# A change to a kernel

A Trainium2 kernel in raw Bass. Each change is traced through the code before it is run; then its result is given, and at the end why.

## The inputs

From the reference program:

~~~python
D_MODEL = 2048
BATCH = 1
SEQ = 256
DEPTH = 1
CHUNK = 64
EPS = 1e-6
S5_GROUPS = 32
S5_GROUP_DIM = 16
S5_WIDTH = S5_GROUPS * S5_GROUP_DIM
S5_STATE = 64
S5_DT_MIN = 1e-3
S5_DT_MAX = 1e-1
HG_HEADS = 6
HG_DK = 128
HG_DV = 128
HG_KEY_WIDTH = HG_HEADS * HG_DK
HG_WIDTH = HG_HEADS * HG_DV
ML_HEADS = 4
ML_DH = 192
ML_WIDTH = ML_HEADS * ML_DH
ML_CONV = 4
MIX_WIDTH = S5_WIDTH + HG_WIDTH + ML_WIDTH
N_BRANCH = 3
FFN_DIM = 5632
FFN_CONV = 3
IN_WIDTHS = (S5_WIDTH,
             HG_KEY_WIDTH, HG_KEY_WIDTH,
             HG_WIDTH, HG_WIDTH,
             ML_WIDTH, ML_WIDTH, ML_WIDTH,
             ML_HEADS, ML_HEADS,
             N_BRANCH * D_MODEL)
IN_TOTAL = 12040
_first_inputs = first_inputs
_narrow_inputs = first_inputs
MLA_HEADS = 8
Q_LORA = 512
KV_LORA = 512
QK_NOPE = 128
QK_ROPE = 64
V_DIM = 128
ROPE_THETA = 10000.0
Q_BLOCK = 128
DIL_HEADS = 8
DIL_DIM = 128
DIL_PATTERNS = ((128, 1), (512, 4), (2048, 16))
DIL_BLOCK = 64
N_BRANCH_2 = 2
def setup_inputs(seed=0):
    out = dict(first_inputs(seed))
    for name, value in second_inputs(seed + 1).items():
        if name != "x":
            out[name + "_2"] = value
    return out
def setup_inputs(seed=0):
    import zlib
    import numpy as np
    out = dict(_drawn_inputs(seed))
    spreads = {}
    factors = {'g_mix_2': 8.0,
     'b_gate_2': 8.0,
     'g_cq_2': 8.0,
     'w_uq_2': 8.0,
     'g_ckv_2': 8.0,
     'w_ukv_2': 6.286,
     'g_q_nope_2': 8.0,
     'g_q_rope_2': 8.0,
     'g_k_nope_2': 8.0,
     'g_k_rope_2': 8.0,
     'g_q_dil_2': 64.0,
     'g_k_dil_2': 64.0,
     'w_o_mla_2': 6.285,
     'g_ffn_2': 29.765}
    for name, (base, spread) in spreads.items():
        noise = np.random.default_rng([zlib.crc32(name.encode()), seed]).standard_normal(out[name].shape)
        drawn = base * np.exp(spread * noise) if base else spread * noise
        out[name] = __import__('jax').numpy.asarray(drawn.astype(out[name].dtype))
    for name, factor in factors.items():
        out[name] = (out[name] * factor).astype(out[name].dtype)
    return out
~~~

## The kernel

This version passes the check below. Parts that the changes do not touch are left out, as marked.

~~~python
from contextlib import ExitStack
import numpy as np
import concourse.bass as bass
from concourse import mybir
F32 = mybir.dt.float32
R32 = mybir.dt.float32r
I32 = mybir.dt.int32
ALU = mybir.AluOpType
ACT = mybir.ActivationFunctionType
AX = mybir.AxisListType
P = 128
T = 256
TB = T // P
D = 2048
KT = D // P
# ... lines 16 to 61 left out
class Count:
# ... lines 63 to 66 left out
    def value(self):
        if self.i is None or self.per == 0:
            return self.base + self.k
        return self.i * self.per + (self.base + self.k)
# ... lines 71 to 75 left out
class Units:
    def __init__(self, landed, rounded, lowered, consumed, drained):
        self.pos = 0
        self.landed, self.rounded, self.lowered, self.consumed, self.drained = (
            [Count(s) for s in sems] for sems in (landed, rounded, lowered, consumed, drained))
    def next(self, drained=True, split=False):
# ... lines 82 to 84 left out
        before, free = self.consumed[s].value(), self.drained[s].value()
# ... lines 86 to 91 left out
        return s, self.landed[s].value(), before, self.consumed[s].value(), free
# ... lines 93 to 102 left out
    def skip(self, n, drained=True, split=False):
# ... lines 104 to 113 left out
    def all_drained(self):
        return [(c.sem, c.value()) for c in self.drained]
def build(nc, t, out):
    with ExitStack() as ctx:
        def sb(name, shape, dt=F32):
            return ctx.enter_context(nc.sbuf_tensor(name, shape, dt))
        def alias(name, base, shape, at=0, more=0):
            return nc.alloc_sbuf_tensor_at(name, shape, R32, offset=base + at * T * 4 + more)
        ring = sb("ring", [P, RING, UNIT])
        ring_base = nc.sbuf_base - RING * UNIT * 4
        xT = sb("xT", [P, KT, T])
        hT = sb("hT", [P, KT, T])
        hT_base = nc.sbuf_base - KT * T * 4
        vec = sb("vec", [P, VCOLS])
        cst = sb("cst", [P, 3, P])
        pick = sb("pick", [P, 3, 2 * HEADS - 1])
        w_if = sb("w_if", [P, KT, 32 + ML])
        ones = sb("ones", [P, P])
        acol = sb("acol", [P, TB, ML])
        lb = sb("lb", [P, 4, HG])
        s5c = sb("s5c", [P, 16, S5_STATES])
        s5p = sb("s5p", [P, S5_STEPS, 2, S5_STATES])
        small = sb("small", [P, 2, 8])
        xms = sb("xms", [P, T])
        xrs = sb("xrs", [P, T])
        xtmp = sb("xtmp", [P, T])
        sb("arena_pad", [P, -nc.sbuf_base % 128 // 4])
        ARENA = nc.sbuf_bytes_remaining // 4 // 16 * 16
        arena = sb("arena", [P, ARENA])
        arena_base = nc.sbuf_base - ARENA * 4
        def tiles(at, n):
            assert at + n * T <= ARENA, (at + n * T, ARENA)
            return arena[:, at:at + n * T].rearrange("p (k t) -> p k t", t=T)
        w_low = alias("w_low", ring_base, [P, RING, UNIT])
        w_high = alias("w_high", arena_base, [P, RING, UNIT], 94, W_SHIFT)
        mix_high, mix_low = (alias(f"mix_{n}", arena_base, [P, KT, T], a) for n, a in (("high", 46), ("low", 62)))
        in2_early = alias("in2_early", hT_base, [P, 8, 2, T])
        in2_mid = alias("in2_mid", arena_base, [P, 3, 2, T], 88)
        in2_next = alias("in2_next", arena_base, [P, 1, 2, T], 127)
        in2_late = alias("in2_late", arena_base, [P, KT - LATE, 2, T], 44)
# ... lines 154 to 161 stand in the diff
        up_early, up_late = alias("up_early", hT_base, [P, 8, 2, T]), alias("up_late", arena_base, [P, 8, 2, T], 78)
        ups = [part[:, k] for part in (up_early, up_late) for k in range(8)]
        acts_both = alias("acts_both", arena_base, [P, 2, FF_TILES, T], 0)
        acts_low, acts_high = acts_both[:, 0], acts_both[:, 1]
        MT = tiles(0, M_TILES)
        VN = arena[:, 34 * T:46 * T].rearrange("p (b h c) -> p b h c", b=TB, c=P)
        G = tiles(46 * T, 48)
        W = 94 * T
        CA, QH, KH = tiles(78 * T, 6), tiles(W + 6 * T, 6), tiles(W + 12 * T, 6)
        rows = arena[0:ML, W + 18 * T:W + 24 * T].rearrange("p (k t) -> p k t", t=T)
        MB, TH = tiles(W + 24 * T, 4), tiles(W + 28 * T, 4)
        PM = arena[:, 78 * T:84 * T].rearrange("p (h c) -> p h c", h=ML)
        HH, MSQ = CA, QH
        HK, HPR, HX1 = tiles(W, 6), tiles(W + 6 * T, 6), tiles(W + 12 * T, 6)
        HX0, HF, HQ = MT[:, CX0:CX0 + 6], MT[:, F0:F0 + 6], MT[:, Q0:Q0 + 6]
        PD = tiles(W + 18 * T, 6)
        PO = arena[:, W + 24 * T:W + 27 * T].rearrange("p (h c) -> p h c", h=HG)
        hmask = arena[:, W + 33 * T:W + 37 * T].bitcast(I32).rearrange("p (l c) -> p l c", l=8)
        HO, HSQ = HX1, HX0
        SR = tiles(W, S5_STATES)
        SI = tiles(OG0 * T, S5_STATES)
        turn_c, turn_s = tiles(W + 16 * T, 4), tiles(W + 20 * T, 4)
        tmp_r, tmp_i = tiles(W + 24 * T, 4), tiles(W + 28 * T, 4)
        GA = tiles(W + 33 * T, 4)
        powers = arena[:, 90 * T:94 * T].rearrange("p (j n a) -> p j n a", j=4, a=S5_SIDE)
        ACTS = tiles(0, FF_TILES)
        cv = tiles(127 * T, 4)
        sum2, square2 = arena[:, 129 * T:130 * T], arena[:, 130 * T:131 * T]
        final_rs, mix2_rs = arena[:, 52 * T:53 * T], arena[:, 53 * T:54 * T]
        P2 = tiles(0, 26)
        VD = arena[:, 26 * T:34 * T].rearrange("p (b h c) -> p b h c", b=TB, c=P)
        G2 = tiles(34 * T, 32)
        QN, QR, KN = tiles(66 * T, 8), tiles(74 * T, 4), tiles(78 * T, 8)
        VM = arena[:, 86 * T:94 * T].rearrange("p (b h c) -> p b h c", b=TB, c=P)
        LSQ, LMS, LRS = tiles(78 * T, 4), tiles(82 * T, 1), tiles(83 * T, 1)
        SQ, MS, RS = tiles(94 * T, 8), tiles(102 * T, 8), tiles(110 * T, 8)
        band = tiles(118 * T, 6)
        CQ, CKV, KR = P2[:, 0:4], P2[:, 4:8], P2[:, 8:10]
        QD, KD = P2[:, 10:18], P2[:, 18:26]
        OA = P2[:, 0:8]
# ... lines 202 to 204 left out
        bank = [ctx.enter_context(nc.psum_tensor(f"bank{i}", [P, 2, T], F32)) for i in range(8)]
# ... lines 206 to 212 left out
        drained = [sem(f"bank_drained{s}") for s in range(RING)]
# ... lines 214 to 220 left out
        dve_chain, act_chain = sem("dve_chain"), sem("act_chain")
        norm_squared, norm_summed = sem("norm_squared"), sem("norm_summed")
        norm_mean, norm_rooted, norm_done = sem("norm_mean"), sem("norm_rooted"), sem("norm_done")
# ... lines 224 to 270 left out
        squares = [xrs, xtmp]
        X_NORM = dict(src=xT, ms=xms, rs=xrs, groups=[None], n=D)
# ... lines 273 to 294 left out
        def _(sp):
            units = Units(landed, rounded, lowered, consumed, drained)
            gains = VAT["mix_norm"] + KT
            def load_x(g):
                sp.dma_start(xT[:, 4 * g:4 * g + 4], t["xT"][:, 4 * g:4 * g + 4]).then_inc(x_landed[g], 16)
# ... lines 300 to 363 left out
            for a, b in stores:
# ... lines 365 to 367 left out
                sp.dma_start(out[:, a:b], xT[:, a:b]).then_inc(x_stored, 16)
            sp.wait_ge(x_stored, 16 * len(stores))
        @block.tensor
        def _(pe):
# ... lines 372 to 375 left out
            norm = [0]
# ... lines 377 to 388 left out
            def unit_split(body, bank_used=True):
                s, _, _, _, free = units.next(split=True)
                pe.wait_ge(lowered[s], units.lowered[s].value())
                if bank_used and (not isinstance(free, int) or free > 0):
                    pe.wait_ge(drained[s], free)
                body(s).then_inc(consumed[s], 1)
            def rounds(n, body):
                with pe.Fori(0, n) as i:
                    units.enter(i)
                    for j in range(RING):
                        unit(body)
                units.leave(n)
            def rounds_split(n, body):
                with pe.Fori(0, n) as i:
                    units.enter(i, split=1)
                    for j in range(RING):
                        unit_split(body)
                units.leave(n)
            def mm3(o, s, c, high, low, first, last):
                c = slice(c * P, (c + 1) * P)
                mm(o, w_high[:, s, c], high, first, False)
                mm(o, w_high[:, s, c], low, False, False)
                return mm(o, w_low[:, s, c], high, False, last)
            def each(x):
                return [x[:, k] for k in range(KT)]
            def project_pairs(pairs, waits=None):
                def body(s):
                    for k in range(KT):
                        if waits:
                            waits(k)
                        c = slice(k * P, (k + 1) * P)
                        mm(bank[s][:], w_high[:, s, c], pairs[k], k == 0, False)
                        last = mm(bank[s][:, 0], w_low[:, s, c], pairs[k][:, 0], False, k == KT - 1)
                    return last
                return body
            def project_split(high, low, waits=None, at=0):
                def body(s):
                    for k in range(KT):
                        if waits:
                            waits(k)
                        last = mm3(bank[at + s][:, 0], s, k, high[k], low[k], k == 0, k == KT - 1)
# ... lines 430 to 444 stand in the diff
                return last
            def tokens(odd, high, low):
                banks = units.token_banks(odd)
                for s in banks:
                    pe.wait_ge(drained[s], units.drained[s].value())
                for q, kept in enumerate(units.token_flags(odd)):
                    s, _, _, _, _ = units.next(kept, True)
                    pe.wait_ge(lowered[s], units.lowered[s].value())
                    for b in range(TB):
                        o, tok = bank_row[banks[b]], slice(b * P, (b + 1) * P)
                        for j in range(4):
                            k, c = 4 * q + j, slice(512 * j, 512 * (j + 1))
                            mm(o, high[k][:, tok], w_high[:, s, c], k == 0, False)
                            mm(o, high[k][:, tok], w_low[:, s, c], False, False)
                            last = mm(o, low[k][:, tok], w_high[:, s, c], False, k == KT - 1)
                    last.then_inc(consumed[s], 1)
            def drained_all():
                for s, n in units.all_drained():
                    pe.wait_ge(s, n)
            raws = [0]
            def raw_unit(project, second=False):
                n = raws[0]
                raws[0] += 1
                def waits(k):
                    pe.wait_ge(raw_lowered, KT * n + k + 1)
                unit_split(project(waits))
                pe.wait_ge(raw_summed, (KT - 1) * raws[0])
                mm(bank[4][:, 0], ones[:], xms[:]).then_inc(norm_summed, 1)
                norm[0] += 1
                if second:
                    pe.wait_ge(raw_summed2, KT - 1)
                    mm(bank[5][:, 0], ones[:], sum2).then_inc(norm_summed, 1)
                    norm[0] += 1
            other_sums = [0]
            def sum_squares():
                n = NORMS[norm[0]]
                norm[0] += 1
                other_sums[0] += 1
                pe.wait_ge(norm_squared, other_sums[0])
# ... lines 484 to 494 left out
            def spread_rows():
                rows_ = NORMS[norm[0] - 1]["rows"]
                casts[0] += 1
                pe.wait_ge(norm_rows, casts[0])
                for h in range(rows_):
                    last = mm(bank[4 + h // 2][:, h % 2], spread(h, rows_), xrs[0:rows_])
                last.then_inc(norm_spread, 1)
            def rows_back():
                pe.wait_ge(norm_done, norm[0])
            def banks_back():
                pe.wait_ge(norm_mean, norm[0])
            def turn_factor():
                for b in range(TB):
                    c = slice(b * ML, (b + 1) * ML)
                    last = mm(bank[RING + 1][:, 1, c], xrs[0:ML, b * P:(b + 1) * P], ident[0:ML, 0:ML])
                last.then_inc(factor_turned, 1)
            def down(m):
                pe.wait_ge(acts_lowered, SPLIT_UP * (m + 1))
                with pe.Fori(0, 8) as i:
# ... lines 514 to 516 left out
                    for b in range(2):
                        pe.wait_ge(down_drained[b], down_free[b].value())
                        down_free[b].add()
                        for q in range(4):
                            s, _, _, _, _ = units.next(False, split=True)
                            pe.wait_ge(lowered[s], units.lowered[s].value())
# ... lines 523 to 535 left out
            mix_highs, mix_lows = each(mix_high), each(mix_low)
            unit_split(project_split(mix_highs, mix_lows, lambda k: pe.wait_ge(start_lowered, k + 1), at=RING))
            for j in range(1, RING):
                unit_split(project_split(mix_highs, mix_lows, at=RING))
                if j == 2:
                    norm[0] += 1
# ... lines 542 to 546 left out
            for j in range(RING):
                unit_split(project_split(mix_highs, mix_lows), bank_used=False)
            unit_split(project_split(mix_highs, mix_lows))
            pe.wait_ge(cst_landed, 48)
            pe.wait_ge(norm_done, 1)
            turn_factor()
            unit_split(project_split(mix_highs, mix_lows))
            for g in range(3):
                tokens(g % 2 == 1, mix_highs, mix_lows)
            rounds_split(6, project_split(mix_highs, mix_lows))
# ... lines 557 to 648 left out
            pe.wait_ge(norm_done, 3)
# ... lines 650 to 658 left out
                        last = mm(bank[4 + n][:, part], ring[r, s, c:c + P], MT[r, U0 + f])
                        if part:
                            last.then_inc(consumed[s] if f % 2 and n == 3 else s5_fed, 1)
                unit(project)
            rounds(4, project)
            unit(project)
            unit(project)
            s = take()
            for f in range(S5_TILES):
                pe.wait_ge(s5_states, f + 1)
                for part, st in enumerate((SR, SI)):
                    for n in range(4):
                        c = (S5_STATES * part + 4 * f + n) * S5_ROWS
                        o = bank[4 + f][S5_ROWS * n:S5_ROWS * (n + 1), part]
                        last = mm(o, ring[:, s, c:c + S5_ROWS], st[:, 4 * f + n])
            last.then_inc(consumed[s], 1)
            unit(project)
            pe.wait_ge(s5_gelu, 1)
            s = take()
            for f in range(S5_TILES):
                for k in range(S5_TILES):
                    c = (f * S5_TILES + k) * P
                    last = mm(bank[4 + f // 2][:, f % 2], ring[:, s, c:c + P], GA[:, k], k == 0, k == 3)
            last.then_inc(consumed[s], 1)
            unit(project)
            y = [(u_high[:, k], y_low[:, U0 + k]) for k in range(4)]
            for m, at in enumerate((Q0, O0)):
                y += [(y_high[:, 6 * m + k], y_low[:, at + k]) for k in range(6)]
            def branches(first):
                def body(s):
                    for o, lo, hi in ((bank[s][:, 1], 4, 10), (bank[RING + s][:, 0], 10, 16), (bank[s][:, 0], 0, 4)):
                        if first:
                            pe.wait_ge(y_lowered, 3 if lo == 0 else 2)
                            pe.wait_ge(s5_gate, 1)
                        for k in range(lo, hi):
                            last = mm3(o, s, k, *y[k], k == lo, k == hi - 1)
                    return last
                return body
            unit_split(branches(True))
# ... lines 698 to 704 stand in the diff
                unit_split(project_pairs(ups))
            rounds_split(21, project_pairs(ups))
# ... lines 707 to 719 stand in the diff
            banks_back()
            sum_squares()
            banks_back()
            def latent(src):
                def body(s):
                    for o in range(4):
                        for k in range(4):
                            c = (o * 4 + k) * P
                            last = mm(bank[s if o < 2 else 4 + s][:, o % 2], ring[:, s, c:c + P], src[:, k],
                                      k == 0, k == 3)
                    return last
                return body
            def latent_tokens(s):
                for b in range(TB):
                    for k in range(4):
                        last = mm(bank_row[s + 4 * b], CKV[:, k, b * P:(b + 1) * P],
                                  ring[:, s, k * 512:(k + 1) * 512], k == 0, k == 3)
                return last
            pe.wait_ge(norm_done, 7)
            for j in range(3):
                unit(latent(CQ))
            pe.wait_ge(norm_done, 8)
            for j in range(2):
                unit(latent(CKV))
            for j in range(2):
                unit(latent_tokens)
            drained_all()
            pe.wait_ge(h_normed, 2 * KT)
            unit(project)
            for j in range(6):
                sum_squares()
                unit(project)
                if j in (0, 4):
                    banks_back()
                else:
                    spread_rows()
                if j < 5:
                    unit(project)
                if j not in (0, 4):
                    rows_back()
            pe.wait_ge(norm_done, 14)
# ... lines 761 to 769 left out
                        last = mm(bank[4 + h % 2][:, b], QR[r, 2 + h // 4, c], KR[r, 1], False, True)
                    else:
                        last = mm(bank[4 + h % 2][:, b], QD[:, h - HEADS, c], KD[:, h - HEADS])
                last.then_inc(at_scored, 1)
            def output(h):
                pe.wait_ge(at_pt, h + 1)
                if h:
                    pe.wait_ge(at_kept, h)
                for b in range(TB):
                    last = mm(bank[7][:, 0], (VM if h < HEADS else VD)[:, b, h % HEADS], PS[h % 2][:, b],
                              b == 0, b == TB - 1)
                last.then_inc(at_out, 1)
            scores(0)
            for h in range(2 * HEADS):
                if h + 1 < 2 * HEADS:
                    scores(h + 1)
                if h:
                    output(h - 1)
                for _ in range(gates_beside(h)):
                    unit(project)
                pe.wait_ge(at_p, h + 1)
                if h:
                    pe.wait_ge(at_pt, h)
                for b in range(TB):
                    for c in range(TB):
                        last = nc.tensor.transpose(bank[6][:, c, b * P:(b + 1) * P],
                                                   ES[h % 2][:, b, c * P:(c + 1) * P], ident)
                last.then_inc(at_turned, 1)
            output(2 * HEADS - 1)
            y2 = [(y2_high[:, k], y2_low[:, k if k < HEADS else k + 2]) for k in range(KT)]
            def branches2(first):
                def body(s):
                    for k in range(KT):
                        if first:
                            pe.wait_ge(y2_lowered, k + 1)
                        last = mm3(bank[s][:, k // HEADS], s, k, *y2[k], k % HEADS == 0, k % HEADS == HEADS - 1)
                    return last
                return body
            unit_split(branches2(True))
# ... lines 809 to 815 stand in the diff
                unit_split(project_pairs(ups))
            rounds_split(21, project_pairs(ups))
            drained_all()
            down(1)
        @block.scalar
        def _(act):
            units = Units(landed, rounded, lowered, consumed, drained)
            chain = Count(act_chain)
            norm = [0]
            A = nc.scalar.activation
            def link(ins):
                ins.then_inc(act_chain, 1)
                chain.add()
                act.wait_ge(act_chain, chain.value())
            def drain(body):
                s, _, _, there, _ = units.next()
                act.wait_ge(consumed[s], there)
                body(s).then_inc(drained[s], 1)
            def rounds(n, body, split=0):
                with act.Fori(0, n) as i:
                    units.enter(i)
                    if split:
                        ahead.enter(i, drained=0, split=1)
                    for j in range(RING):
                        if split:
                            round_weights(UNIT)
                        drain(lambda s: body(s, i * RING + j))
                units.leave(n)
                if split:
                    ahead.leave(n)
            ahead = Units(landed, rounded, lowered, consumed, drained)
            def round_weights(cols):
                s, there, _, _, _ = ahead.next(False, split=True)
                act.wait_ge(landed[s], there)
                A(w_high[:, s, 0:cols], ring[:, s, 0:cols], ACT.Copy).then_inc(rounded[s], 1)
            def round_rounds(n, cols):
                with act.Fori(0, n) as i:
                    ahead.enter(i, drained=0, split=1)
                    for j in range(RING):
# ... lines 855 to 866 left out
            def round_merged(n, high, whole):
                s, _, _, _, free = units.next()
                act.wait_ge(drained[s], free + 1)
                A(high[:, n], whole[:, n], ACT.Copy).then_inc(merged_rounded, 1)
            def merge(high, whole, split):
                if not split:
                    ahead.skip(units.pos + KT - ahead.pos, False)
                for n in range(KT):
                    if split or n >= KT - AHEAD:
                        round_weights(UNIT)
                    if n:
                        round_merged(n - 1, high, whole)
                round_merged(KT - 1, high, whole)
            raws = [0]
            def square_raw(n):
                if n >= 2:
                    act.wait_ge(raw_summed, (KT - 1) * raws[0] + max(n - 2, 1))
                A(squares[n % 2][:], xT[:, n], ACT.Square).then_inc(raw_squared, 1)
            def round_raw(gain):
                norm[0] += 1
                for n in range(KT):
# ... lines 888 to 890 left out
                    A(ups[n][:, 0], xT[:, n], ACT.Copy, scale=v(gain, n)).then_inc(raw_rounded, 1)
                    square_raw(n)
                raws[0] += 1
            def round_down_raw():
                def high(n):
                    A(in2_high[n], xT[:, n], ACT.Copy, scale=s5c[:, 0, n:n + 1]).then_inc(raw_rounded, 1)
                act.wait_ge(gains_made, 1)
                for n in range(KT):
                    for q in range(4):
                        s, _, _, there, _ = units.next(False)
                        round_weights(DOWN * P if 4 * n + q + AHEAD < 4 * KT else UNIT)
                        if n == KT - 1 and q == 0:
                            act.wait_ge(consumed[s], there)
                            for k in range(LATE, KT - 1):
                                high(k)
                    act.wait_ge(down_drained[n % 2], 1 + n // 2 + 1)
                    if n < LATE or n == KT - 1:
                        high(n)
# ... lines 909 to 911 left out
                    A(square2 if n else sum2, xT[:, n], ACT.Square, scale=v("final_norm", n)).then_inc(raw_squared2, 1)
# ... lines 913 to 915 left out
            def square():
                n = NORMS[norm[0]]
                norm[0] += 1
                act.wait_ge(norm_done, norm[0] - 1)
                A(n["sq"], n["src"], ACT.Square).then_inc(norm_squared, 1)
            def root():
                n = NORMS[norm[0] - 1]
                act.wait_ge(norm_mean, norm[0])
                if "rows" in n:
                    m, r = xms[0:n["rows"]], xrs[0:n["rows"]]
                else:
                    m, r = ((n[k][:] if n[k] in (xms, xrs) else n[k]) for k in ("ms", "rs"))
# ... lines 928 to 932 left out
            for g in range(4):
                act.wait_ge(x_landed[g], 16)
                for k in range(4 * g, 4 * g + 4):
                    A(mix_high[:, k], xT[:, k], ACT.Copy, scale=v("mix_norm", k)).then_inc(start_rounded, 1)
                if g == 0:
                    round_weights(UNIT)
            for g in range(4):
# ... lines 940 to 942 left out
                A(hT[:, c], xT[:, c], ACT.Square).then_inc(start_squared, 1)
            round_weights(UNIT)
            norm[0] += 1
# ... lines 946 to 1053 left out
            act.wait_ge(norm_done, 3)
# ... lines 1055 to 1075 left out
            merge(out_high, G, True)
# ... lines 1077 to 1080 left out
            def copy_half():
                p = (units.pos - 1) % RING
                act.wait_ge(drained[p], units.drained[p].value())
# ... lines 1084 to 1086 left out
            def pair_round(i, cols, late, first=False):
                for j in range(2):
                    round_weights(cols[2 * j])
                    if first and j == 0:
                        root()
                        act.wait_ge(norm_done, norm[0])
                    copy_half()
                    if late[j]:
                        act.wait_ge(ff_done, acts.value())
# ... lines 1096 to 1098 left out
                    act.wait_ge(conv_made, convs.value())
# ... lines 1100 to 1113 left out
            def feed_forward():
# ... lines 1115 to 1121 left out
                act.wait_ge(consumed[(units.pos - 1) % RING], units.consumed[(units.pos - 1) % RING].value())
                A(acts_high[:, SPLIT_UP:last], ACTS[:, SPLIT_UP:last], ACT.Copy).then_inc(acts_rounded, 1)
                act.wait_ge(ff_done, acts.value())
# ... lines 1125 to 1127 left out
            for j in range(2):
                round_weights(UNIT)
                norm[0] += 1
# ... lines 1131 to 1206 left out
            merge(out2_high, G2, True)
# ... lines 1208 to 1213 left out
        def _(dve):
# ... lines 1215 to 1217 left out
            norm = [0]
            M, ADD, SUB, MAX, MIN = ALU.mult, ALU.add, ALU.subtract, ALU.max, ALU.min
            def link(ins):
                ins.then_inc(dve_chain, 1)
                chain.add()
                dve.wait_ge(dve_chain, chain.value())
            def stt(o, a, s, b, op0=M, op1=M, **kw):
                return V.scalar_tensor_tensor(out=o, in0=a, scalar=s, in1=b, op0=op0, op1=op1, **kw)
            def tt(o, a, b, op=M):
                return V.tensor_tensor(o, a, b, op)
            ahead = Units(landed, rounded, lowered, consumed, drained)
            def lower_weights(cols):
                s, _, _, _, _ = ahead.next(False, split=True)
                dve.wait_ge(rounded[s], ahead.rounded[s].value())
                tt(w_low[:, s, 0:cols], ring[:, s, 0:cols], w_high[:, s, 0:cols].bitcast(F32), SUB)\
                    .then_inc(lowered[s], 1)
            def reciprocal_root():
                n = NORMS[norm[0]]
                norm[0] += 1
                dve.wait_ge(norm_summed, norm[0])
# ... lines 1238 to 1246 left out
                dve.wait_ge(norm_rooted, norm[0])
                refine(ms, rs, xtmp[:] if one else n["sq"][:, 0:G_])
# ... lines 1249 to 1256 left out
            def row_factors():
                n = NORMS[norm[0]]
                norm[0] += 1
                casts[0] += 1
                dve.wait_ge(norm_summed, norm[0])
                ms, rs, tmp = xms[0:n["rows"]], xrs[0:n["rows"]], xtmp[0:n["rows"]]
                V.tensor_scalar(ms, bank[4][0:n["rows"], 0], 1.0 / n["n"], EPS, M, ADD).then_inc(norm_mean, 1)
                dve.wait_ge(norm_rooted, norm[0])
# ... lines 1265 to 1280 left out
            for k in range(KT):
                dve.wait_ge(start_rounded, k + 1)
                stt(mix_low[:, k], xT[:, k], v("mix_norm", k), mix_high[:, k].bitcast(F32), M, SUB)\
# ... lines 1284 to 1293 left out
            norm[0] += 1
            dve.wait_ge(norm_summed, norm[0])
            V.tensor_scalar(xms[:], bank[RING][:, 1], 1.0 / D, EPS, M, ADD).then_inc(norm_mean, 1)
            lower_weights(UNIT)
            dve.wait_ge(norm_rooted, norm[0])
            refine(xms[:], xrs[:], xtmp[:])
            V.tensor_copy(xtmp[:, 0:1], xrs[:, 0:1]).then_inc(norm_done, 1)
# ... lines 1301 to 1349 left out
            def s5_table(j, k):
                tmp = xtmp[:].rearrange("p (n a) -> p n a", a=S5_SIDE)
# ... lines 1352 to 1389 left out
            def empty(u):
# ... lines 1391 to 1393 left out
                tt(MT[:, n], bank[s + RING if u < RING else s][:, 0], xrs[:]).then_inc(drained[s], 1)
            MIX = 46
            for u in range(MIX):
# ... lines 1397 to 1420 left out
                if u >= MIX - KT:
                    k = u - (MIX - KT)
                    stt(hT[:, k], xT[:, k], v("mix_norm", k), xrs[:]).then_inc(h_normed, 1)
# ... lines 1424 to 1483 left out
            tt(MT[:, O0:O0 + 6], HH, MT[:, O0:O0 + 6]).then_inc(norm_done, 1)
            dve.wait_ge(norm_done, 2)
# ... lines 1486 to 1523 left out
            tt(HQ, HO, MT[:, OG0:OG0 + 6]).then_inc(norm_done, 1)
            dve.wait_ge(norm_done, 3)
# ... lines 1526 to 1592 left out
            def merge(g, high, low, split):
# ... lines 1594 to 1597 left out
                def lower_merged(n):
                    dve.wait_ge(merged_rounded, KT * base + n + 1)
                    tt(low[:, n], g[:, 0, n], high[:, n].bitcast(F32), SUB).then_inc(merged_lowered, 1)
                for n in range(KT):
                    s, _, _, there, free = units.next()
                    if split or n >= KT - AHEAD:
                        lower_weights(UNIT)
                    if n > 1:
                        lower_merged(n - 2)
                    if n == KT - 1:
                        lower_merged(n - 1)
                    dve.wait_ge(consumed[s], there)
                    pair = tt(g[:, 0:2, n], g[:, 0:2, n], bank[s][:])
                    if last_bank:
                        pair.then_inc(dve_chain, 1)
                        chain.add()
                        pair = tt(g[:, 2, n], g[:, 2, n], bank[RING + s][:, 0])
                    link(pair)
                    last = tt(g[:, 0, n], g[:, 0, n], g[:, 1, n], ADD)
                    if last_bank:
                        link(last)
                        last = tt(g[:, 0, n], g[:, 0, n], g[:, 2, n], ADD)
                    last.then_inc(drained[s], 1)
                    if n == KT - 1:
                        dve.wait_ge(drained[s], free + 1)
                lower_merged(KT - 1)
            raws = [0]
            def lower_raw(n, high, low, gain):
                dve.wait_ge(raw_rounded, KT * raws[0] + n + 1)
                stt(low, xT[:, n], gain, high.bitcast(F32), M, SUB).then_inc(raw_lowered, 1)
            def sum_raw(n):
                if n == 0:
                    return
                dve.wait_ge(raw_squared, KT * raws[0] + n + 1)
                if n > 1:
                    dve.wait_ge(raw_summed, (KT - 1) * raws[0] + n - 1)
                tt(xms[:], squares[0][:] if n == 1 else xms[:], squares[n % 2][:], ADD).then_inc(raw_summed, 1)
            def residual_raw(gain):
                for n in range(KT):
# ... lines 1637 to 1643 stand in the diff
                    if n == KT - 1:
                        dve.wait_ge(drained[s], free + 1)
                lower_raw(KT - 1, ups[KT - 1][:, 0], ups[KT - 1][:, 1], v(gain, KT - 1))
                sum_raw(KT - 1)
                raws[0] += 1
            def raw_root():
                rs = reciprocal_root()
                V.tensor_copy(xtmp[:, 0:1], rs[:, 0:1]).then_inc(norm_done, 1)
                dve.wait_ge(norm_done, norm[0])
            def sum_raw2(n):
                if n:
                    dve.wait_ge(raw_squared2, n + 1)
                    if n > 1:
                        dve.wait_ge(raw_summed2, n - 1)
                    tt(sum2, sum2, square2, ADD).then_inc(raw_summed2, 1)
            def down_raw():
                def low(n):
                    lower_raw(n, in2_high[n], in2_low[n], s5c[:, 0, n:n + 1])
                for n in range(KT):
                    b = n % 2
                    for q in range(4):
                        s, _, _, there, _ = units.next(False)
                        lower_weights(DOWN * P if 4 * n + q + AHEAD < 4 * KT else UNIT)
                        if n == KT - 1 and q == 1:
                            for k in range(LATE, KT - 1):
                                low(k)
                    dve.wait_ge(consumed[s], there)
                    link(tt(xT[:, n], xT[:, n], bank[4 + b][:, 0], ADD))
                    tt(xT[:, n], xT[:, n], bank[4 + b][:, 1], ADD).then_inc(down_drained[b], 1)
                    if n < LATE or n == KT - 1:
                        low(n)
                    sum_raw(n)
                    sum_raw2(n)
                raws[0] += 1
            def down(after):
                def turn(i, cols):
                    for b in range(2):
                        for q in range(4):
                            s, _, _, there, _ = units.next(False)
# ... lines 1683 to 1686 left out
                        x = xT[:, bass.ds(n, 1)]
# ... lines 1688 to 1698 left out
            merge(G.rearrange("p (m n) t -> p m n t", n=KT), out_high, out_low, True)
# ... lines 1700 to 1702 left out
            pairs, convs, acts = Count(silu_pair), Count(conv_made), Count(acts_rounded)
            halves = Count(half_copied)
            def convolved(n, half, o, s):
                def w(c):
                    return vec[:, bass.ds(n * 4 + (VAT["ffn_conv"] + c), 1)]
                x = xtmp[:]
                halves.add()
                dve.wait_ge(half_copied, halves.value())
                tt(x, bank[s][:, 0], xms[:], ADD).then_inc(drained[s], 1)
                dve.wait_ge(drained[s], units.drained[s].value())
                link(tt(x, x, xrs[:]))
# ... lines 1714 to 1717 left out
            def made_half(last, half):
                if half == 0:
                    last.then_inc(conv_made, 1)
                    convs.add()
                    dve.wait_ge(conv_made, convs.value())
                else:
                    link(last)
            def scaled(n, half, o, s):
                halves.add()
                dve.wait_ge(half_copied, halves.value())
                tt(o, bank[s][:, 0], xms[:], ADD).then_inc(drained[s], 1)
                dve.wait_ge(drained[s], units.drained[s].value())
                made_half(tt(o, o, xrs[:]), half)
            def pair_round(i, cols, made, first=False):
                for j in range(2):
# ... lines 1733 to 1739 left out
                    pairs.add()
                    dve.wait_ge(silu_pair, pairs.value())
                    tt(ACTS[:, bass.ds(i * 2 + j, 1)], cv[:, 2 * j:2 * j + 1], cv[:, 2 * j + 1:2 * j + 2])\
                        .then_inc(ff_done, 1)
            def feed_forward(made, links):
                acts.add(SPLIT_UP)
                pair_round(0, [UNIT] * RING, made, first=True)
                with dve.Fori(0, 20) as i:
                    units.enter(i)
                    ahead.enter(i, drained=0, split=1)
                    chain.enter(i, links)
                    pairs.enter(i, 2)
                    halves.enter(i, RING)
                    convs.enter(i, 2)
                    pair_round(i + 1, [UNIT] * RING, made)
                units.leave(20)
                ahead.leave(20)
                chain.leave(20)
                pairs.leave(20)
                halves.leave(20)
                convs.leave(20)
                pair_round(21, [UNIT] * 2 + [DOWN * P] * 2, made)
                for part in (slice(SPLIT_UP, FF_TILES - 2), slice(FF_TILES - 2, FF_TILES)):
                    acts.add()
                    dve.wait_ge(acts_rounded, acts.value())
                    tt(acts_low[:, part], ACTS[:, part], acts_high[:, part].bitcast(F32), SUB)\
                        .then_inc(last_acts_lowered, 1)
            feed_forward(convolved, 14)
            dve.wait_ge(gains_made, 1)
            down_raw()
            base = units.pos
            lower_weights(UNIT)
            norm[0] += 1
            dve.wait_ge(norm_summed, norm[0])
            V.tensor_scalar(xms[:], bank[4][:, 0], 1.0 / D, EPS, M, ADD).then_inc(norm_mean, 1)
            lower_weights(UNIT)
            dve.wait_ge(norm_rooted, norm[0])
            refine(xms[:], xrs[:], xtmp[:], to=final_rs)
            V.tensor_copy(xtmp[:, 0:1], final_rs[:, 0:1]).then_inc(norm_done, 1)
            norm[0] += 1
            dve.wait_ge(norm_summed, norm[0])
            link(tt(xms[:], final_rs, final_rs))
            link(stt(xms[:], bank[5][:, 0], 1.0 / D, xms[:], M, M))
            V.tensor_scalar(xms[:], xms[:], EPS, None, ADD).then_inc(norm_mean, 1)
            lower_weights(UNIT)
            dve.wait_ge(norm_rooted, norm[0])
            refine(xms[:], xrs[:], xtmp[:], to=mix2_rs)
            link(tt(xrs[:], final_rs, mix2_rs))
            V.tensor_copy(xtmp[:, 0:1], xrs[:, 0:1]).then_inc(norm_done, 1)
            IN2 = 26
            for u in range(IN2):
                while ahead.pos - base < min(IN2, max(u + AHEAD + 1, 5)):
# ... lines 1792 to 1798 stand in the diff
            ahead.skip(8, False, split=True)
            drained_all()
            for src, gain in ((CQ, "g_cq"), (CKV, "g_ckv")):
                rs = reciprocal_root()
                for k in range(4):
                    last = stt(src[:, k], src[:, k], v(gain, k), rs[:, 0])
                last.then_inc(norm_done, 1)
            dve.wait_ge(x_normed, KT)
            for k in range(KT):
                stt(hT[:, k], xT[:, k], v("g_mix", k), mix2_rs).then_inc(h_normed, 1)
            units.skip_tokens(2)
            units.skip(7)
            drained_all()
            cos, sin = band[:, 4:5], band[:, 5:6]
            def rope(x1, x2, n):
                c, s = cos.broadcast_to([P, n, T]), sin.broadcast_to([P, n, T])
                a, b, c2 = MS[:, 0:n], MS[:, 2:2 + n], MS[:, 4:4 + n]
                link(tt(a, x1, c))
                link(tt(b, x2, s))
                link(tt(c2, x1, s))
                link(tt(x1, a, b, SUB))
                link(tt(b, x2, c))
                tt(x2, c2, b, ADD).then_inc(norm_done, 1)
            def heads(x, gain):
                row_factors()
                for j in range(HEADS // 2):
                    last = stt(x[:, 2 * j:2 * j + 2], x[:, 2 * j:2 * j + 2], v(gain), bank[4 + j][:])
                last.then_inc(norm_done, 1)
            rs = reciprocal_root()
            for half in range(2):
                last = stt(KR[:, half], KR[:, half], v("g_k_rope", half), rs[:, 0])
            link(last)
            dve.wait_ge(band_landed, 16)
            rope(KR[:, 0:1], KR[:, 1:2], 1)
            heads(QD, "g_q_dil")
            heads(KD, "g_k_dil")
            skip(1)
            heads(QN, "g_q_nope")
            rs = reciprocal_root()
# ... lines 1838 to 1845 left out
            dve.wait_ge(norm_done, 14)
# ... lines 1847 to 1881 left out
            merge(G2.rearrange("p (m n) t -> p m n t", n=KT), out2_high, out2_low, True)
# ... lines 1883 to 1886 left out
        def _(pool):
            ahead = Units(landed, rounded, lowered, consumed, drained)
            acts = Count(acts_rounded)
            def lower(low, whole, high):
                return nc.gpsimd.tensor_tensor(low, whole, high.bitcast(F32), ALU.subtract)
            def lower_acts():
                with pool.Fori(0, SPLIT_UP) as i:
                    acts.enter(i, 1)
                    acts.add()
                    pool.wait_ge(acts_rounded, acts.value())
# ... lines 1897 to 1900 left out
            def lower_weights():
                s, _, _, _, _ = ahead.next(False, split=True)
                pool.wait_ge(rounded[s], ahead.rounded[s].value())
# ... lines 1904 to 1935 left out
def host_layout(g):
# ... lines 1937 to 2012 left out
    a["xT"] = np.ascontiguousarray(g["x"][0].T.reshape(KT, P, T).transpose(1, 0, 2))
# ... lines 2014 to 2044 left out
~~~

## The check

Each version is built for the chip and then run in the instruction-level simulator with its race detector on. The run must end, and the outputs must be finite and agree with the reference within bounds. A version can fail by a data race, a semaphore race, a deadlock, NaN or inf, wrong values, a read of memory that it has not written, or a refusal by the build. The simulator fills memory that was never written with NaN and refuses most reads of bytes that still belong to an earlier tile.

## Change 1, to the kernel above

~~~diff
--- before.py
+++ after.py
@@ -154,8 +154,9 @@
         in2 = [part[:, k] for part, n in ((in2_early, 8), (in2_mid, 3), (in2_next, 1), (in2_late, KT - LATE))
                for k in range(n)]
         in2_high, in2_low = [x[:, 0] for x in in2], [x[:, 1] for x in in2]
-        out_high, out_low = (alias(f"out_{n}", arena_base, [P, KT, T], a) for n, a in (("high", 28), ("low", 46)))
-        out2_high, out2_low = (alias(f"out2_{n}", arena_base, [P, KT, T], a) for n, a in (("high", 18), ("low", 34)))
+        out_both = alias("out_both", arena_base, [P, 2, KT + 2, T], 28)
+        out2_both = alias("out2_both", arena_base, [P, 2, KT, T], 18)
+        out_high, out_low, out2_high, out2_low = out_both[:, 0], out_both[:, 1], out2_both[:, 0], out2_both[:, 1]
         y_high, y_low = alias("y_high", arena_base, [P, 12, T], 4), alias("y_low", arena_base, [P, M_TILES, T], 0)
         u_high = alias("u_high", hT_base, [P, S5_TILES, T])
         y2_high, y2_low = alias("y2_high", arena_base, [P, KT, T], 66), alias("y2_low", arena_base, [P, 26, T], 0)
@@ -430,15 +431,16 @@
                     return last
                 return body
             merges = [0]
-            def merged_out(high, low):
+            def merged_out(both):
                 n = merges[0]
                 merges[0] += 1
                 def waits(k):
                     pe.wait_ge(merged_lowered, KT * n + k + 1)
-                unit_split(project_split(high, low, waits))
+                pairs = [both[:, :, k] for k in range(KT)]
+                unit_split(project_pairs(pairs, waits))
                 for j in range(3):
-                    unit_split(project_split(high, low))
-                rounds_split(3, project_split(high, low))
+                    unit_split(project_pairs(pairs))
+                rounds_split(3, project_pairs(pairs))
             def project(s):
                 for k in range(KT):
                     last = mm(bank[s][:, 0], ring[:, s, k * P:(k + 1) * P], hT[:, k], k == 0, k == KT - 1)
@@ -698,7 +700,7 @@
             for j in range(3):
                 unit_split(branches(False))
             rounds_split(3, branches(False))
-            merged_out(each(out_high), each(out_low))
+            merged_out(out_both)
             drained_all()
             raw_unit(lambda waits: project_pairs(ups, waits))
             for j in range(3):
@@ -707,13 +709,13 @@
             down(0)
             for b in range(2):
                 pe.wait_ge(down_drained[b], 1 + KT // 2)
-            raw_unit(lambda waits: project_split(in2_high, in2_low, waits), second=True)
-            unit_split(project_split(in2_high, in2_low))
-            rounds_split(2, project_split(in2_high, in2_low))
+            raw_unit(lambda waits: project_pairs(in2, waits), second=True)
+            unit_split(project_pairs(in2))
+            rounds_split(2, project_pairs(in2))
             banks_back()
             rows_back()
             turn_factor()
-            rounds_split(4, project_split(in2_high, in2_low))
+            rounds_split(4, project_pairs(in2))
             tokens(False, in2_high, in2_low)
             sum_squares()
             tokens(True, in2_high, in2_low)
@@ -809,7 +811,7 @@
             for j in range(3):
                 unit_split(branches2(False))
             rounds_split(3, branches2(False))
-            merged_out(each(out2_high), each(out2_low))
+            merged_out(out2_both)
             drained_all()
             raw_unit(lambda waits: project_pairs(ups, waits))
             for j in range(3):
@@ -1637,7 +1639,8 @@
                     s, _, _, there, free = units.next()
                     lower_weights(UNIT)
                     dve.wait_ge(consumed[s], there)
-                    tt(xT[:, n], xT[:, n], bank[s][:, 0], ADD).then_inc(drained[s], 1)
+                    link(tt(xT[:, n], xT[:, n], bank[s][:, 0], ADD))
+                    tt(xT[:, n], xT[:, n], bank[s][:, 1], ADD).then_inc(drained[s], 1)
                     if n:
                         lower_raw(n - 1, ups[n - 1][:, 0], ups[n - 1][:, 1], v(gain, n - 1))
                         sum_raw(n - 1)
@@ -1792,7 +1795,10 @@
                     lower_weights(UNIT)
                 s, _, _, there, _ = units.next()
                 dve.wait_ge(consumed[s], there)
-                tt(P2[:, u], bank[s][:, 0], xrs[:]).then_inc(drained[s], 1)
+                tt(P2[:, u], bank[s][:, 0], xrs[:])
+                tt(xtmp[:], bank[s][:, 1], xrs[:]).then_inc(drained[s], 1)
+                dve.wait_ge(drained[s], units.drained[s].value())
+                link(tt(P2[:, u], P2[:, u], xtmp[:], ADD))
                 if 6 <= u < 6 + KT:
                     k = u - 6
                     stt(xT[:, k], xT[:, k], v("final_norm", k), final_rs).then_inc(x_normed, 1)
~~~

### Trace

1. The hunks, in order.
 - 154: `out_both` [P, 2, 18, T] at tile 28 and `out2_both` [P, 2, 16, T] at tile 18; four old names become views.
 - 430: `merged_out(both)` uses `project_pairs` on `both[:, :, k]`, banks 0 to 3, both halves.
 - 698 and 809: the two callers.
 - 707: fourteen units over `in2` change from `project_split` to `project_pairs`.
 - 1637: `residual_raw` adds both bank halves to xT, with a `dve_chain` link.
 - 1792: the IN2 drain gives P2[:, u] from both halves through `xtmp`.

2. Addresses. The plane step in `out_both` is KT + 2 = 18 tiles, so plane 1 starts at 28 + 18 = 46, the old low address. In `out2_both` it is 16 tiles, 18 + 16 = 34, also the old one. Tile 15 is at 43 and 61 in the first, and at 33 and 49 in the second. The extra tiles 44, 45, 62 and 63 are named by the shape, but `range(KT)` never reaches them. The printed merge writes `high[:, n]` and `low[:, n]` with n below 16. These aliases allocate no more space.

3. Operands. `both[:, :, k]` is [P, 2, T], a moving operand of 2 x 256 = 512 columns with a step of 18 or 16 tiles between halves. Both steps stay inside the partition row. The output `bank[s][:]` is 512 fp32 = 2 KiB, one bank, which the Trainium skill's PSUM page gives as the limit for one matmul. `in2` holds `part[:, k]`, each [P, 2, T], and `pairs[k][:, 0]` is its high half. Both operands remain float32r aliases.

4. Arithmetic for one unit. At k = 0 the wide matmul starts both halves: half 0 gets w_high·high, half 1 gets w_high·low. The next matmul adds w_low·high to half 0 without a start flag. At k = 7 both add; at k = 15 the narrow one closes. Half 0 plus half 1 equals the three products of `mm3`. Could stale bytes of half 1 survive from `branches`? No: the k = 0 matmul covers both halves and clears written-bits over the whole bank.

5. Input waits. In `merged_out`, trip k waits `merged_lowered` at KT·n + k + 1: 1, 8 and 16 for the first merge; 17, 24 and 32 for the second. `lower_merged` first waits the matching `merged_rounded`, then writes low. Thus both planes of tile k exist before its wide read. Other tiles between the planes may be in flight, but the access pattern names only two disjoint tiles. For in2, trip k waits raw_lowered; `down_raw` lowers 0 to LATE - 1, then the late ones up to 14, then 15, so count k + 1 covers tile k. Closed.

6. Bank release. `unit_split` waits `drained[s]` before the bank is rewritten. In `residual_raw`, n = 0, 1, 15 all run the same pair: the linked add reads half 0, DVE waits the chain, then the second add reads xT and half 1 and increments `drained[s]`. The release now follows both reads. The ACT side takes xT[:, n] under drained, and the increment is still on the last xT write. `lower_raw(n - 1)` reads tiles finished one trip earlier; n = 15 has its explicit `drained` wait. Closed.

7. Link counts. Do the added increments break `chain.enter(i, links)` with 14? `residual_raw` is a Python loop ahead of `feed_forward`, so its 16 links change only the base, which `Count` carries. IN2 is also a Python loop of 26, adding 26 outside any Fori. Each link adds to the semaphore and count together.

8. IN2, u = 0. `tt(P2[:, 0], bank[0][:, 0], xrs[:])` has no increment. The next DVE instruction writes xtmp from half 1 and increments `drained[0]`. DVE waits that value, then adds P2 and xtmp. Is the first P2 write visible? The Trainium skill (VectorE page) says a same-engine read-after-write needs a semaphore or an intervening DVE op, and its PSUM page calls the queue strict FIFO. Here an intervening op's completion is waited on, so the older write is behind it. The kernel's KR code has the same shape: two `stt` writes, `link(last)`, then `rope` reads both. The same order lets the one `drained` increment cover the read of half 0.

9. xtmp. At u = 1 and u = 25, the rewrite follows the link of the previous add, so the earlier read is complete. At u = 0 the preceding writer is `V.tensor_copy(xtmp[:, 0:1], ...)` on the same in-order engine: write after write, nothing reads column 0. ACT's squares into xtmp belong to `round_raw`/`round_down_raw`, and they were consumed by `sum_raw` before the norms. `refine` is finished, since `link(tt(xrs[:], final_rs, mix2_rs))` follows it. PE's `turn_factor` reads xrs, not xtmp.

10. Self-wait. `units.drained[s].value()` after `units.next()` is the count including this trip, as in `convolved`. The incrementing instruction precedes the wait and depends on nothing later, so no cycle is formed.

11. Readers of P2. The final P2 write now comes after the drained increment, and only dve_chain reports it. For u = 3 a reader that waits exactly `drained[3]` for CQ could meet the add. On DVE, `drained_all` is followed by in-order work and the last add is linked. PE reads CQ after norm_done 7, CKV after 8, and later heads after h_normed or norm waits, all raised after the loop. ACT's square of CKV waits norm_done 7, also after it. ACT's square of CQ waits norm_done 6 plus something in the lines left out (1131 to 1206). If that wait covers a later unit's drained count, the link of u = 3 lies before it. PE asks for this square only after `tokens(False)`, past all 26 units. The deciding line is not printed, so this stays a residual risk.

12. Weighing. Values, bank halves, addresses and counts agree. The riskiest new access is the P2 add after the bank's release; for printed readers `link(tt(P2[:, u], P2[:, u], xtmp[:], ADD))`, placed before the next trip and before later norm_done increments, closes it. The forecast is a pass, with the unseen ACT wait for CQ as the chief doubt, which would be a data race.

Verdict before the run: it passes the check (chance of passing: 77 in 100).

### Result

The version failed with a data race.

~~~text
RaceCondition: Single-core race (core 0)
WRITE(xtmp) without proper synchronization with prior op WRITE(xtmp) which is DVE instruction #1527, but this WRITE is only synchronized with DVE instructions through #1526.
Prior Instruction I-11091 : DVE TensorCopy wait:S[dve_chain]>=719 out=[dt.float32@xtmp_set:[[256, 128], [1, 1]]] in=[dt.float32@xrs_set:[[256, 128], [1, 1]]]  update:S[norm_done]++1
Current Instruction I-11094 : DVE TensorTensor out=[dt.float32@xtmp_set:[[256, 128], [1, 256]]] in=[dt.float32@bank0_set+256:[[512, 128], [1, 256]], dt.float32@xrs_set:[[256, 128], [1, 256]]] op=AluOpType.mult  update:S[bank_drained0]++1
~~~

## Trying a fix

I-11091 is the DVE `V.tensor_copy(xtmp[:, 0:1], xrs[:, 0:1])` before `IN2 = 26`, DVE #1527; its completion raises `norm_done`, which DVE never waits. I-11094, the added `tt(xtmp[:], bank[s][:, 1], xrs[:])` at u = 0, rewrites column 0 while ordered only through #1526, the linked product. Step 9 dismissed this pair as in-order, which alone does not order these two overlapping writes. DVE must wait its own `norm_done` count, as `raw_root` does; once before the loop suffices, since later rewrites follow a wait. A related slip: `drained` now rises before the final add to `P2[:, u]`, so it no longer reports that tile as finished. An unprinted ACT wait likely relies on it. Chaining the `xtmp` write and releasing on the add mends this.

~~~diff
--- before.py
+++ after.py
@@ -1790,4 +1790,5 @@
             link(tt(xrs[:], final_rs, mix2_rs))
             V.tensor_copy(xtmp[:, 0:1], xrs[:, 0:1]).then_inc(norm_done, 1)
+            dve.wait_ge(norm_done, norm[0])
             IN2 = 26
             for u in range(IN2):
@@ -1797,7 +1798,7 @@
                 dve.wait_ge(consumed[s], there)
                 tt(P2[:, u], bank[s][:, 0], xrs[:])
-                tt(xtmp[:], bank[s][:, 1], xrs[:]).then_inc(drained[s], 1)
+                link(tt(xtmp[:], bank[s][:, 1], xrs[:]))
+                tt(P2[:, u], P2[:, u], xtmp[:], ADD).then_inc(drained[s], 1)
                 dve.wait_ge(drained[s], units.drained[s].value())
-                link(tt(P2[:, u], P2[:, u], xtmp[:], ADD))
                 if 6 <= u < 6 + KT:
                     k = u - 6
~~~

The new wait covers #1527 before I-11094. Six DVE norms precede it, each with one increment, so `norm[0]` should match `norm_done` at 6. In each trip the chain wait covers both bank reads and the first P2 write; the `drained` wait covers the add before `xtmp` is rewritten. Neither wait needs later work, and the increments per trip are unchanged. The remaining risk is an unprinted reader or a value error that the early race hid. Chance of passing: 86 in 100.

The patched version passed the check.

The run confirms the two edits together, not each alone; it was not on a chip. The `norm_done` wait cures the reported race. The second edit rests on a guess at a left-out ACT wait, unproven; it adds order, holding each bank until an add that reads no bank. "which DVE never waits" is too wide: DVE waits `norm_done` later, at `dve.wait_ge(norm_done, 14)`.

## Why change 1 failed

DVE issue order alone does not order two overlapping writes; between them there must be a wait that covers the earlier one's completion or an explicit drain. At u = 0 the loop's wait on `consumed` brings no knowledge of the copy. Before the change the drain wrote only `P2[:, u]` and left `xtmp` alone.

Chip harm is unclear. The Trainium skill's VectorE page measures stale reads after writes, and says one intervening DVE op removes them; the `P2` multiply stands between these writes.

The trace in hindsight. Step 9 met the exact pair, then closed it with "write after write, nothing reads column 0". Column 0 of the new write is read by `link(tt(P2[:, u], P2[:, u], xtmp[:], ADD))`, so a copy that landed late would matter.

The printed `raw_root` shows one form of the missing wait: the same kind of copy with `norm_done`, followed at once by `dve.wait_ge(norm_done, norm[0])`.

Step 1 miscounted the `in2` units: 1 + 1 + 2·4 + 4·4 = 26, which is `IN2`, not fourteen.

Step 8's unlinked first `P2` write is covered by the wait on the next DVE write's increment: `drained` in the failing version, `dve_chain` in the patched version. Step 11's doubt about the CQ square was not the reported fault, and no run shows that any reader met it.

To carry over. When a change gives a scratch buffer a new use, find its last accesses on every engine, the same engine included. Then check that before the first new write the writing engine has drained explicitly, for its own earlier compute, or has waited, directly or through other waits, for an increment that covers their completion. It may be the access's own increment or, for a compute access, that of a later compute instruction of the same in-order engine.
